# A change to a kernel

A Trainium2 kernel in Tile. Each change is traced through the code before it is run; then its result is given, and at the end why.

## The inputs

From the reference program:

~~~python
D_MODEL = 1024
BATCH = 1
SEQ = 1024
DEPTH = 1
PLE_DIM = 256
EPS = 1e-6
A_HEAD_DIM = 128
A_HEADS = (D_MODEL // 2) // A_HEAD_DIM
A_DIM = A_HEADS * A_HEAD_DIM
QKV_CONV_WIDTH = 4
CHUNK = 64
POOL_WINDOWS = (2, 4, 8, 16)
POOL_GROUPS = len(POOL_WINDOWS)
POOL_DIM = D_MODEL // 4
POOL_GROUP_DIM = POOL_DIM // POOL_GROUPS
CONV_HEADS = 4
CONV_DIM = D_MODEL // 4
CONV_WIDTH = 3
D_MIX = A_DIM + POOL_DIM + CONV_DIM
IN_SIZES = (A_DIM, A_DIM, A_DIM, A_DIM, A_HEADS, A_HEADS, POOL_DIM, CONV_DIM, CONV_DIM, CONV_DIM)
D_IN = sum(IN_SIZES)
D_FF = -(-8 * D_MODEL // (3 * 256)) * 256
kernel_name = 'hybrid_parallel_deltanet_pool_shortconv'
_drawn_inputs = setup_inputs
def setup_inputs(seed: int = 0) -> dict:
    key = jax.random.key(seed)
    ks = jax.random.split(key, 24)
    f32 = jnp.float32
    nrm = lambda k, shape, scale: jax.random.normal(k, shape, f32) * scale
    dt = jnp.exp(jax.random.uniform(ks[5], (DEPTH, A_HEADS), f32, np.log(1e-3), np.log(1e-1)))
    return {
        'x': nrm(ks[0], (BATCH, SEQ, D_MODEL), 1.0),
        'p': nrm(ks[1], (DEPTH, BATCH, SEQ, PLE_DIM), 1.0),
        'norm1_g': 1.0 + nrm(ks[2], (DEPTH, D_MODEL), 0.02),
        'w_in': nrm(ks[3], (DEPTH, D_MODEL, D_IN), D_MODEL ** -0.5),
        'conv_qkv': nrm(ks[4], (DEPTH, QKV_CONV_WIDTH, 3 * A_DIM), QKV_CONV_WIDTH ** -0.5),
        'a_log': jnp.log(jax.random.uniform(ks[6], (DEPTH, A_HEADS), f32, 1.0, 16.0)),
        'dt_bias': jnp.log(jnp.expm1(dt)),
        'onorm_g': 1.0 + nrm(ks[7], (DEPTH, A_HEAD_DIM), 0.02),
        'pool_w': nrm(ks[8], (DEPTH, POOL_GROUPS, POOL_GROUP_DIM, POOL_GROUP_DIM), POOL_GROUP_DIM ** -0.5),
        'pool_scale': 1.0 + nrm(ks[9], (DEPTH, POOL_DIM), 0.02),
        'sconv_w': nrm(ks[10], (DEPTH, CONV_WIDTH, CONV_DIM), CONV_WIDTH ** -0.5),
        'w_out': nrm(ks[11], (DEPTH, D_MIX, D_MODEL), D_MIX ** -0.5),
        'norm2_g': 1.0 + nrm(ks[12], (DEPTH, D_MODEL), 0.02),
        'w_gate': nrm(ks[13], (DEPTH, D_MODEL, D_FF), D_MODEL ** -0.5),
        'w_up': nrm(ks[14], (DEPTH, D_MODEL, D_FF), D_MODEL ** -0.5),
        'w_down': nrm(ks[15], (DEPTH, D_FF, D_MODEL), D_FF ** -0.5),
        'ple_proj': nrm(ks[16], (DEPTH, PLE_DIM, D_MODEL), PLE_DIM ** -0.5),
        'ple_gate': nrm(ks[17], (DEPTH, D_MODEL, D_MODEL), D_MODEL ** -0.5),
        'final_g': 1.0 + nrm(ks[18], (D_MODEL,), 0.02),
    }
def setup_inputs(seed=0):
    import zlib
    import numpy as np
    out = dict(_drawn_inputs(seed))
    spreads = {}
    factors = {'norm1_g': 2.87,
     'onorm_g': 89.114,
     'pool_scale': 95.486,
     'norm2_g': 14.799,
     'final_g': 24.422,
     'ple_gate': 23.8,
     'p': 8.0,
     'ple_proj': 8.0}
    for name, (base, spread) in spreads.items():
        noise = np.random.default_rng([zlib.crc32(name.encode()), seed]).standard_normal(out[name].shape)
        drawn = base * np.exp(spread * noise) if base else spread * noise
        out[name] = __import__('jax').numpy.asarray(drawn.astype(out[name].dtype))
    for name, factor in factors.items():
        out[name] = (out[name] * factor).astype(out[name].dtype)
    return out
~~~

## The kernel

This version passes the check below. Parts that the changes do not touch are left out, as marked.

~~~python
import heapq
from contextlib import ExitStack
import concourse.bass as bass
import concourse.tile as tile
from concourse import mybir
from concourse.masks import make_identity
from concourse._compat import with_exitstack
F32 = mybir.dt.float32
F32R = mybir.dt.float32r
AF = mybir.ActivationFunctionType
ALU = mybir.AluOpType
PSUM = bass.MemoryType.PSUM
DRAM = bass.MemoryType.DRAM
P = 128
S = 1024
HALF = 512
D = 1024
KT = 8
NH = 4
NT = 8
NFF = 22
EPS = 1e-6
# ... lines 23 to 28 stand in the diff
        self.now, self.seq, self.due, self.free, self.chain = 0.0, 0, [], {}, 0.0
    def left(self):
        return max(0.0, self.chain - self.now) + 0.15
    def lag(self, name):
        return max(0.0, self.free.get(name, 0.0) - self.now) + 0.05
# ... lines 34 to 36 left out
    def take(self, slots):
        for ev in slots.take():
            self.until(ev)
    def spawn(self, gen, delay=0.0):
        self.seq += 1
        heapq.heappush(self.due, (self.now + delay, self.seq, gen))
    def step(self):
        _, _, gen = heapq.heappop(self.due)
# ... lines 45 to 48 left out
        if isinstance(w, tuple):
            ev, delay = w
        elif isinstance(w, Event):
            ev, delay = w, 0.0
        else:
            ev, delay = None, w
        if ev is not None and not ev.done:
            ev.waiting.append((gen, delay))
        else:
            self.spawn(gen, max(delay, ev.at + delay - self.now if ev is not None else 0.0))
# ... lines 59 to 62 left out
    def until(self, *events):
        while not all(e.done for e in events):
            self.now = max(self.now, self.due[0][0])
# ... lines 66 to 79 stand in the diff
        fast = op in ("tensor_scalar", "tensor_copy") and "in_" not in kw
        return 0.07 + n * (0.0083 if op == "reciprocal" else 0.00052 if fast or op == "memset" else 0.00104)
    def __getattr__(self, op):
        f = getattr(self.engine, op)
        if op == "dma_start":
            return f
        def call(*a, **kw):
            fl = self.flow
            fl.chain = max(fl.free.get(self.name, 0.0), fl.now, fl.chain) + self.cost(op, a, kw)
# ... lines 89 to 91 left out
class Event:
    def __init__(self, flow, count=1):
        self.flow, self.count, self.done, self.at, self.waiting = flow, count, False, 0.0, []
    def set(self, delay=0.0):
        self.count -= 1
        self.at = max(self.at, self.flow.now + delay)
        if self.count == 0:
            self.done = True
            for gen, d in self.waiting:
                self.flow.spawn(gen, self.at - self.flow.now + d)
class Slots:
    def __init__(self, flow, n):
        self.flow, self.n, self.queue = flow, n, []
    def take(self):
        if self.n == 0:
            self.queue.append(Event(self.flow))
            yield self.queue[-1]
        else:
            self.n -= 1
    def after(self, n):
        left = [n]
        def used():
            left[0] -= 1
            if left[0] == 0:
                self.give()
        return used
    def give(self):
        if self.queue:
            self.queue.pop(0).set()
        else:
            self.n += 1
# ... lines 123 to 139 left out
):
    nc = tc.nc
    pe, sync = nc.tensor, nc.sync
    ctx.enter_context(tc.manual_schedule())
    fl = Flow()
    vec, act, pool = Engine(fl, nc.vector, "vec"), Engine(fl, nc.scalar, "act"), Engine(fl, nc.gpsimd, "pool")
    const = ctx.enter_context(tc.tile_pool(name="const", bufs=1))
    stg = ctx.enter_context(tc.tile_pool(name="stg", bufs=2))
# ... lines 148 to 163 stand in the diff
    def bank(small=False):
        if small:
            return psB.tile([P, HALF], F32, tag="dn", name=nm("dn"))
        fl.take(mm_slots)
        ps = psA.tile([P, HALF], F32, tag="mm", name=nm("mm"))
# ... lines 169 to 171 left out
        if id(ps) in held:
            held.remove(id(ps))
            mm_slots.give()
    def bc(col, n):
        return col.unsqueeze(2).broadcast_to([col.shape[0], col.shape[1], n])
    def q4(ap):
        return ap.rearrange("p (t c) -> p t c", c=P)
    def half(hf):
        return slice(hf * HALF, (hf + 1) * HALF)
# ... lines 181 to 192 left out
        vec.tensor_tensor(out=lo, in0=raw, in1=hi.bitcast(F32), op=ALU.subtract)
    def split_unit(raw, u=unit):
        hi, lo = u(F32R), u(F32R)
        split(raw, hi, lo)
        return hi, lo
# ... lines 198 to 201 left out
    class Weights:
        def __init__(self, srcs):
            self.srcs, self.raw, self.running, self.ready = list(srcs), [], [], []
        def fetch(self):
            if self.srcs and len(self.raw) < 2:
                src, kind = self.srcs.pop(0)
                raw = stg.tile([P, KT, P], F32, tag="wr", name=nm("wr"))
                sync.dma_start(out=raw, in_=src)
                self.raw.append((raw, kind))
        def split_next(self):
            raw, kind = self.raw.pop(0)
            hi, lo = w_tiles(*kind())
# ... lines 214 to 218 left out
        def prepare(self, n=1):
            for _ in range(n):
                if self.raw:
                    self.running.append(self.split_next())
                    fl.spawn(self.running[-1])
        def next(self):
            while not self.ready:
                for _ in self.running.pop(0):
                    pass
            self.running = [g for g in self.running if g.gi_frame is not None]
# ... lines 229 to 235 stand in the diff
                mm(out, lhsT, rhs, i == 0 and lhsT is wh and rhs is ah, i == n - 1 and lhsT is wl)
                c += 1
                if c % quantum == 0 or c == 3 * n:
                    fl.tick(T_R * out.shape[-1] / HALF * (quantum if c % quantum == 0 else c % quantum))
    def gemm(w, acts, order=range(KT), small=False):
        ps = bank(small)
        products(ps, [(w[0][:, k, :], w[1][:, k, :]) + acts[k] for k in order])
        return ps
# ... lines 244 to 257 stand in the diff
    w0 = [w_tiles(), w_tiles(), tuple(big(F32R).rearrange("p (k c) -> p k c", c=P) for _ in range(2))]
# ... lines 259 to 265 stand in the diff
            k, hf = divmod(len(xq), 2)
            x = unit()
            sync.dma_start(out=x, in_=xT[k, :, half(hf)])
# ... lines 269 to 275 stand in the diff
    w0_load(0, ra)
# ... lines 277 to 298 left out
    def x_proc():
        todo = {(0, 0): (0, ra, 0), (0, 1): (1, ra, 0), (1, 0): (2, ra, 0),
                (2, 0): (0, rb, 1), (2, 1): (1, rb, 1), (3, 0): (2, rb, 1)}
        for k in range(KT):
            for hf in range(2):
# ... lines 304 to 308 left out
                hi, lo = unit(F32R), unit(F32R)
                act.activation(out=hi, in_=x, func=AF.Copy, scale=g)
                sq = unit()
                act.activation(out=sq, in_=x, func=AF.Square)
                vec.scalar_tensor_tensor(out=lo, in0=x, scalar=g, in1=hi.bitcast(F32),
                                         op0=ALU.mult, op1=ALU.subtract)
                hT[hf][k] = (hi, lo)
                x_ev[k][hf].set(fl.left())
# ... lines 317 to 319 left out
                    pool.tensor_tensor(out=ssq1[hf], in0=ssq1[hf], in1=sq, op=ALU.add)
# ... lines 321 to 327 stand in the diff
            mm(ps[:, t:t + 1], ssq[:, t * P:(t + 1) * P], ones[:, 0:1], True, True)
        fl.pe(n * T_F)
        ms = const.tile([P, 4], F32, tag="ms", bufs=2, name=nm("ms"))
        vec.tensor_scalar(out=ms[:, 0:n], in0=ps[:, 0:n], scalar1=1.0 / D, scalar2=EPS,
                          op0=ALU.mult, op1=ALU.add)
        rs = const.tile([P, 4], F32, tag="rs", bufs=2, name=nm("rs"))
        pool.tensor_tensor(out=rs[:, 0:n], in0=ms[:, 0:n], in1=mhalf[:, 0:n], op=ALU.pow)
        yield fl.left()
        return rs
    def rows(rs, dg, n=4):
        for t in range(n):
            vec.tensor_scalar(out=dg[:, t * P:(t + 1) * P], in0=ident, scalar1=rs[:, t:t + 1],
                              scalar2=None, op0=ALU.mult)
        yield fl.left()
        ps = bank(True)
        mm(ps[:, 0:n * P], ones, dg[:, 0:n * P], True, True)
        fl.pe(n * T_R)
        return ps
# ... lines 346 to 352 left out
        ps = yield from rows(rs1[hf], unit())
# ... lines 354 to 357 left out
    for hf in range(2):
        fl.spawn(rstd1(hf))
    beta, ekl, egl = (small([P, NT, NH], n) for n in ("beta", "ekl", "egl"))
    gce = small([P, 2, 32], "gce")
    gc = gce[:, 0, :].rearrange("p (t h) -> p t h", h=NH)
    egc = gce[:, 1, :].rearrange("p (t h) -> p t h", h=NH)
    gc_d = scr.tile([2, NT, NH, P], F32, name="gc_d")
    w_d = scr.tile([NH, 2, P, HALF], F32, name="w_d")
    gates_done = Event(fl)
    w_done = [Event(fl, 2) for _ in range(NH)]
    def gates(ab_sb):
        yield rs_done[0]
        yield rs_done[1]
        ps = bank(True)
# ... lines 372 to 376 left out
        for hf in range(2):
# ... lines 378 to 385 left out
        vec.tensor_tensor(out=ya, in0=abt[:, :, 0:4], in1=abt[:, :, 8:12], op=ALU.add)
        vec.tensor_tensor(out=yb, in0=abt[:, :, 4:8], in1=abt[:, :, 12:16], op=ALU.add)
        vec.tensor_tensor(out=ya, in0=ya, in1=rep(V_DT), op=ALU.add)
# ... lines 389 to 393 left out
        vec.tensor_scalar(out=den, in0=un, scalar1=2.0, scalar2=None, op0=ALU.add)
        vec.reciprocal(out=den, in_=den)
        vec.tensor_tensor(out=un, in0=un, in1=den, op=ALU.mult)
        vec.tensor_tensor(out=s2, in0=un, in1=un, op=ALU.mult)
        vec.tensor_scalar(out=pol, in0=s2, scalar1=1.0 / 17.0, scalar2=None, op0=ALU.mult)
        for n in (15, 13, 11, 9, 7, 5, 3):
            vec.scalar_tensor_tensor(out=pol, in0=pol, scalar=1.0 / n, in1=s2, op0=ALU.add, op1=ALU.mult)
        vec.scalar_tensor_tensor(out=pol, in0=pol, scalar=1.0, in1=un, op0=ALU.add, op1=ALU.mult)
        vec.tensor_scalar(out=ya, in0=ya, scalar1=0.0, scalar2=None, op0=ALU.max)
        vec.scalar_tensor_tensor(out=ya, in0=pol, scalar=2.0, in1=ya, op0=ALU.mult, op1=ALU.add)
        vec.scalar_tensor_tensor(out=gg, in0=ya, scalar=-1.0,
                                 in1=ea.unsqueeze(1).broadcast_to([P, NT, NH]),
                                 op0=ALU.mult, op1=ALU.mult)
        vec.tensor_scalar(out=beta, in0=beta, scalar1=1.0, scalar2=None, op0=ALU.add)
        vec.reciprocal(out=beta, in_=beta)
        yield fl.left()
        ps = bank(True)
# ... lines 411 to 415 left out
        vec.tensor_copy(out=gce[:, 0, :], in_=ps[:, 0:32])
        vec.tensor_copy(out=gl, in_=ps[:, 32:64])
        act.activation(out=gce[:, 1, :], in_=gce[:, 0, :], func=AF.Exp)
        vec.tensor_tensor(out=ekl.rearrange("p t h -> p (t h)"), in0=gl, in1=gce[:, 0, :], op=ALU.subtract)
# ... lines 420 to 422 left out
        ps = bank(True)
# ... lines 424 to 426 left out
        vec.tensor_copy(out=gcT, in_=ps[0:64, 0:P])
        sync.dma_start(out=gc_d.rearrange("a t h c -> (a t h) c"), in_=gcT)
        gates_done.set()
        ws = []
        todo = [(h, hf) for h in range(NH) for hf in range(2)]
        for h, hf in todo:
            w = unit(shape=(P, 4, P))
# ... lines 434 to 447 stand in the diff
        def evac(ps, hf):
            yield rstd_done[1]
            yield from pre_slots.take()
            t = pre.tile([P, HALF + 3], F32, tag="pre", name=nm("pre"))
            if hf == 0:
                pool.memset(t[:, 0:3], 0.0)
            else:
                act.copy(out=t[:, 0:3], in_=prev[0][:, HALF:HALF + 3])
                used()
            vec.tensor_tensor(out=t[:, 3:], in0=ps, in1=rstdB[hf], op=ALU.mult)
            free(ps)
            prev[0] = t
            a = dst(hf)
            act.activation(out=a, in_=q4(t[:, 0:HALF]), func=AF.Copy, scale=vt[:, tap:tap + 1])
            yield fl.left()
            for i in range(1, 4):
                vec.scalar_tensor_tensor(out=a, in0=q4(t[:, i:i + HALF]),
                                         scalar=vt[:, tap + i:tap + i + 1],
                                         in1=a, op0=ALU.mult, op1=ALU.add)
                yield fl.left()
            used() if hf == 0 else pre_slots.give()
            act.activation(out=a, in_=a, func=AF.Silu)
            ready[hf].set(fl.left())
        return evac
    def z_evac(h):
        def evac(ps, hf):
            t = unit()
            vec.tensor_tensor(out=t, in0=ps, in1=rstdB[hf], op=ALU.mult)
            free(ps)
            act.activation(out=t, in_=t, func=AF.Silu)
            act.dma_start(out=zs_d[h, hf], in_=t)
            z_done[h][hf].set(fl.left() + 2.6)
            yield 0
        return evac
    def events(*shape):
# ... lines 483 to 493 stand in the diff
    zs_d = scr.tile([NH, 2, P, HALF], F32, name="zs_d")
    U = small([P, 2, NT, P], "U")
    EA = small([64, 2, NT, 64], "EA")
    pool.memset(U, 0.0)
    pool.memset(EA, 0.0)
    tmp = small([P, 144], "tmp")
    ld_d = scr.tile([2, 2, NT, 4, 32, 32], F32, name="ld_d")
    td_d = scr.tile([2, 2, 2, NT, 4, 32, 16], F32, name="td_d")
    def sumsq(ps, h, s, hf):
        for t in range(4):
            jk = one.tile([P, P], F32, tag="jk", bufs=2, name=nm("jk"))
            act.activation(out=jk, in_=ps[:, t * P:(t + 1) * P], func=AF.Square,
                           accum_out=ssk[:, h, s, hf * 4 + t:hf * 4 + t + 1])
    def transposes(src):
        ps = bank(True)
        for t in range(4):
            pe.transpose(out=ps[:, t * P:(t + 1) * P], in_=src[:, t, :], identity=ident)
        fl.pe(4 * T_T)
        return ps
    def k_prep(h, hf):
# ... lines 514 to 578 stand in the diff
        for g in range(2):
            pool.memset(Tp[64 * g:64 * g + 64].rearrange("p m i -> p (m i)")[:, 16 * g::33], 1.0)
        yield 2.5
        for g in range(2):
            sync.dma_start(out=Lp[64 * g:64 * g + 64], in_=ld_d[pr].rearrange("i t b m j -> (i t b) m j"))
        yield 3.0
        for j in range(31):
            n, c = 31 - j, j // 2 + 1
            tv = tmp[:, 0:n * c].rearrange("p (m i) -> p m i", i=c)
# ... lines 588 to 594 stand in the diff
        Eg = unit(shape=(P, 2, 2 * NT, 16))
        yield 2.2
        sync.dma_start(out=Eg, in_=td_d[pr].rearrange("g i t b m x -> (b m) g (i t) x"))
# ... lines 598 to 603 stand in the diff
            if b < 2:
# ... lines 605 to 607 left out
        for ps, b in ((xa, 0), (xb, 2)):
            lo, up = slice(32 * b, 32 * b + 32), slice(32 * b + 32, 32 * b + 64)
# ... lines 610 to 616 stand in the diff
        act.copy(out=X[64:96, :], in_=xb[64:96, :])
        yield fl.left()
        ya_, yb_ = bank(True), bank(True)
        for ps, b in ((ya_, 0), (yb_, 2)):
            lo = slice(32 * b, 32 * b + 32)
            for i in range(2):
                for t in range(NT):
                    n = (i * NT + t) * 32
                    mm(ps[lo, n:n + 32], E[lo, i, t, :], X[lo, n:n + 32], True, True)
                    if b == 0:
                        mm(ps[32:64, n:n + 32], X[lo, n:n + 32], E[lo, i, t, :], True, True)
# ... lines 628 to 630 left out
        act.mul(U[64:96, :, :, 96:128], c32(yb_[64:96, :]), -1.0)
        act.mul(U[0:32, :, :, 32:64], c32(ya_[0:32, :]), -1.0)
        act.mul(EA[32:64, :, :, 0:32], c32(ya_[32:64, :]), -1.0)
        yield fl.left()
        X2 = [Lp.rearrange("p m i -> p (m i)")[:, i * HALF:(i + 1) * HALF] for i in range(2)]
# ... lines 636 to 642 stand in the diff
        yield fl.left()
        for i in range(2):
            ps = bank(True)
            for t in range(NT):
                mm(ps[0:64, t * 64:(t + 1) * 64], EA[:, i, t, :], X2[i][0:64, t * 64:(t + 1) * 64], True, True)
# ... lines 648 to 674 stand in the diff
        St = [None, None]
        A = [[None, None], [None, None]]
        hs = (2 * pr, 2 * pr + 1)
# ... lines 678 to 683 stand in the diff
            yield vb_ev[h][0]
            yield vb_ev[h][1]
# ... lines 686 to 691 stand in the diff
            if u == 2:
                for h in hs:
                    fl.spawn(o_finish(h, hf, finish))
            vt_ = [vb[h][hf][:, u, :] for h in hs]
            if t > 0:
# ... lines 697 to 703 stand in the diff
                                             in1=vt_[i], op0=ALU.mult, op1=ALU.add)
# ... lines 705 to 709 left out
            for i in range(2):
                mm(ps[:, i * P:(i + 1) * P], U[:, i, t, :], r[i], True, True)
            vn = one.tile([P, 2, P], F32, tag="vn", bufs=2, name=nm("vn"))
# ... lines 713 to 715 left out
            So = list(St)
            if t < NT - 1:
# ... lines 718 to 720 left out
                for i, h in enumerate(hs):
                    sn = one.tile([P, P], F32, tag="st", bufs=4, name=nm("st"))
                    if t > 0:
                        vec.scalar_tensor_tensor(out=sn, in0=St[i], scalar=egl[:, t, h:h + 1],
# ... lines 725 to 727 left out
                    St[i] = sn
                fl.pe(2 * T_F)
            state = fl.chain
# ... lines 731 to 737 stand in the diff
                jk = one.tile([P, P], F32, tag="jk", bufs=2, name=nm("jk"))
                act.activation(out=jk, in_=pso[:, i * P:(i + 1) * P], func=AF.Square,
                               accum_out=osq[:, h, t:t + 1])
                act.copy(out=vt_[i], in_=pso[:, i * P:(i + 1) * P])
            fl.pe(2 * T_F)
# ... lines 743 to 756 stand in the diff
                                 op0=ALU.mult, op1=ALU.add)
        pool.tensor_tensor(out=of[:, h, sl], in0=m, in1=mhalf[:, 0:4], op=ALU.pow)
        yield fl.left()
        vec.tensor_tensor(out=vb[h][hf], in0=vb[h][hf], in1=bc(of[:, h, sl], P), op=ALU.mult)
        yield fl.left()
        ps = transposes(vb[h][hf])
        yield 0.2
        vec.scalar_tensor_tensor(out=z, in0=ps, scalar=vt[:, V_ON:V_ON + 1], in1=z,
                                 op0=ALU.mult, op1=ALU.mult)
        yield from finish(h, hf, z)
    mix = [[None] * KT, [None] * KT]
    mx_d = scr.tile([KT, 2, P, HALF], F32, name="mx_d")
    mx_ev = events(KT, 2)
    mix_done = [Event(fl, KT), Event(fl, KT)]
    in_done = events(2)
    def to_dram(k, hf, t):
        pool.dma_start(out=mx_d[k, hf], in_=t)
        mx_ev[k][hf].set(fl.left() + 2.6)
        yield 0
# ... lines 776 to 791 stand in the diff
        bufc, prod, used = {}, {}, pre_slots.after(2)
        c_ev, h_ev = events(2), events(2)
        def use_c(ps, hf):
            t = unit()
# ... lines 796 to 799 left out
        def use_h(ps, hf):
            yield from pre_slots.take()
# ... lines 802 to 833 left out
    HB = 16
    def pool_evac(c):
        xs = [None]
        n_ev = Event(fl, 2)
        def evac(ps, hf):
            if hf == 0:
                xs[0] = big()
                fl.spawn(pool_rest(c, xs, n_ev))
            vec.tensor_tensor(out=xs[0][:, half(hf)], in0=ps, in1=rstdB[hf], op=ALU.mult)
            free(ps)
            n_ev.set(fl.left())
            yield 0
        return evac
# ... lines 847 to 853 stand in the diff
        vec.tensor_tensor(out=sa[:, 1:], in0=xs[:, 1:], in1=xs[:, :S - 1], op=ALU.add)
        yield fl.left()
        sh = 2
        while sh < lv[1]:
            r = slice(0, P) if sh < lv[0] else slice(64, P)
            for a0, b0 in ((HALF, S), (sh, HALF)):
                tt = unit()
                vec.tensor_tensor(out=tt[r, 0:b0 - a0], in0=sa[r, a0:b0], in1=sa[r, a0 - sh:b0 - sh],
                                  op=ALU.add)
                vec.tensor_copy(out=sa[r, a0:b0], in_=tt[r, 0:b0 - a0])
                yield fl.left()
            sh *= 2
        first = one.tile([P, HB], F32, tag="plf", bufs=1, name=nm("plf"))
        vec.tensor_tensor(out=first, in0=sa[:, 0:HB], in1=vt[:, V_ICNT + c * HB:V_ICNT + (c + 1) * HB],
                          op=ALU.mult)
        vec.tensor_tensor(out=first, in0=first, in1=xs[:, 0:HB], op=ALU.subtract)
        vec.scalar_tensor_tensor(out=sa, in0=sa, scalar=vt[:, V_IWIN + c:V_IWIN + c + 1],
                                 in1=xs, op0=ALU.mult, op1=ALU.subtract)
        vec.tensor_copy(out=sa[:, 0:HB], in_=first)
        yield fl.left()
        for hf in range(2):
            ps = bank(True)
            mm(ps, pw_sb[:, c, :], sa[:, half(hf)], True, True)
            fl.pe(4 * T_R)
# ... lines 878 to 908 stand in the diff
    srcs += [(w_out[j], tuple) for _ in range(2) for j in range(KT)]
    for f in range(NFF):
        srcs += [(w_gate[f], tuple), (w_up[f], tuple),
                 (w_down[f].rearrange("p (j c) -> p j c", c=P), lambda: (wd, "dh", "dl"))]
    srcs += [(ple_proj[k].rearrange("p (j c) -> p j c", c=P), lambda: (wd, "dh", "dl")) for k in range(2)]
    srcs += [(ple_gate[j], tuple) for _ in PLE for j in range(KT)]
    wts = Weights(srcs)
    for h in range(NH):
        for hf in range(2):
            for f in (k_prep, q_prep, v_prep):
                fl.spawn(f(h, hf))
    for pr in range(2):
# ... lines 921 to 924 left out
    assert tuple(b for b, _, _ in blocks[:N0]) == first
# ... lines 926 to 939 left out
        for sl in blocks[b][2]:
            fl.take(sl)
        for hf in range(2):
# ... lines 943 to 948 left out
    vec.tensor_tensor(out=abw[:, :, 8:16], in0=abr, in1=abw[:, :, 0:8].bitcast(F32), op=ALU.subtract)
    ab_sb = [unit(), unit()]
    for hf in range(2):
        ps = bank(True)
        for k in range(KT):
            for i, ab in enumerate((abw, abz)):
                mm(ps[0:16, :], ab[:, k, :], hT[hf][k][i], k + i == 0, k + i == KT)
# ... lines 956 to 963 stand in the diff
        w = wts.next()
        for hf in range(2):
# ... lines 966 to 969 left out
            if blk == blocks[-1][0]:
                in_done[hf].set(0.3)
# ... lines 972 to 975 left out
    x1_ev = [Event(fl, KT), Event(fl, KT)]
    h2_ev = [Event(fl, KT), Event(fl, KT)]
# ... lines 978 to 984 stand in the diff
        vec.tensor_tensor(out=x, in0=ps, in1=xl, op=ALU.add)
        free(ps)
        xl_load(hf * KT + j + 1)
        if j == 0:
            ssq2[hf] = unit()
            act.activation(out=ssq2[hf], in_=x, func=AF.Square)
        else:
            sq = unit()
# ... lines 993 to 996 left out
    def norm2(hf):
        yield x1_ev[hf]
        rs = yield from rstd(ssq2[hf])
        ps = yield from rows(rs, unit())
        yield 0.3
        for j in range(KT):
# ... lines 1003 to 1005 left out
            h2[hf][j] = split_unit(t)
            h2_ev[hf].set(fl.left())
            yield fl.left()
    xl_load(0)
    for hf in range(2):
        fl.until(mix_done[hf])
        fl.spawn(norm2(hf))
        for j in range(KT):
            w = wts.next()
            wts.prepare()
# ... lines 1016 to 1025 stand in the diff
        vec.tensor_tensor(out=x1[hf][j], in0=ps, in1=x1[hf][j], op=ALU.add)
        yield fl.left()
        if last:
            x2[hf][j] = split_unit(x1[hf][j])
            x2_ev[hf].set(fl.left())
    def down(group, last=False):
        for hf in range(2):
            for j in range(KT):
                ps = bank(True)
                products(ps, [(w[0][:, j, :], w[1][:, j, :]) + a[hf] for w, a in group])
                fl.spawn(down_evac(ps, j, hf, last), 0.3)
    def ff_gate(ps, t):
        act.activation(out=t, in_=ps, func=AF.Silu)
        free(ps)
        yield 0
    def ff_up(ps, t, a, hf):
# ... lines 1042 to 1066 stand in the diff
            fl.spawn(ff_gate(ps, ts_[hf]), 0.3)
            if hf == 0:
                wts.prepare()
        wu = wts.next()
        for hf in range(2):
            ps = gemm(wu, h2[hf])
            fl.spawn(ff_up(ps, ts_[hf], a, hf), 0.3)
# ... lines 1074 to 1079 left out
        group.append((wdn, a))
    fl.spawn(p_proc())
    wts.prepare(2)
    fl.tick(2.0)
# ... lines 1084 to 1090 stand in the diff
        vec.tensor_tensor(out=t[:, 0:n], in0=t[:, 0:n], in1=pp[:, 0:n], op=ALU.mult)
        x = x1[hf][j][:, r]
        vec.tensor_tensor(out=x, in0=t[:, 0:n], in1=x, op=ALU.add)
        yield fl.left()
        if j == 0:
            ssq.append(t)
# ... lines 1097 to 1101 left out
        ev.set(fl.left())
    fin = Event(fl, len(PLE))
    def norm3(hf, r, ssq, ev):
# ... lines 1105 to 1111 stand in the diff
            vec.scalar_tensor_tensor(out=x, in0=x, scalar=vt[:, V_FG + j:V_FG + j + 1], in1=ps[:, 0:n],
                                     op0=ALU.mult, op1=ALU.mult)
            sync.dma_start(out=outT[j, :, half(hf)][:, r], in_=x)
            yield fl.left()
        fin.set()
    pw = [wts.next(), wts.next()]
    def embed(hf, r, j):
        ps = bank(True)
        products(ps[:, 0:r.stop - r.start],
                 [(pw[k][0][:, j, :], pw[k][1][:, j, :]) + tuple(a[:, r] for a in pH[hf][k]) for k in range(2)])
# ... lines 1122 to 1125 left out
    for i, (hf, r, j) in enumerate(steps):
        if j == 0:
            ssq, ev = [], Event(fl, KT)
# ... lines 1129 to 1132 left out
        ps = bank()
# ... lines 1134 to 1139 left out
def layout(inputs):
# ... lines 1141 to 1144 left out
    def blocks(w):
# ... lines 1146 to 1177 left out
def kernel(**inputs):
# ... lines 1179 to 1183 left out
    for name, arr in layout(inputs).items():
        arrays[f"in_{name}_dram"] = arr
        args.append(nc.dram_tensor(f"in_{name}_dram", arr.shape, mybir.dt.from_np(arr.dtype),
                                   kind="ExternalInput").ap())
    args.append(nc.dram_tensor("out_0_dram", (KT, P, S), F32, kind="ExternalOutput").ap())
# ... lines 1189 to 1193 left out
~~~

## The check

Each version is built for the chip and then run in the instruction-level simulator with its race detector on. The run must end, and the outputs must be finite and agree with the reference within bounds. A version can fail by a data race, a semaphore race, a deadlock, NaN or inf, wrong values, a read of memory that it has not written, or a refusal by the build. The simulator fills memory that was never written with NaN and refuses most reads of bytes that still belong to an earlier tile. Tile gives a tile its slot at its first write; tiles of one tag take their slots in the order in which the code first writes them, while other ready work may be reordered; a deadlock over slots is found when the kernel is built. The race detector takes semaphore waits and drains, with what follows from them, as order. Queue order serves between TensorE's matmuls and transposes, except in the row-tile case below; on another engine it does not order a compute instruction's write after an earlier compute instruction's read, whatever the distance. It also counts as data races, when nothing orders them, two engines on one PSUM bank and 32-partition quadrant, reads included; two matmuls from different row tiles of one tiling mode into one bank and quadrant; and two Pool instructions in which different Q7 cores both read or both write the same 16 partitions, the cores being counted from each operand's start partition. A wait on an engine's compute instruction covers its earlier compute instructions. Most reads of SBUF or PSUM bytes last written under another tensor's name are refused, padding included.

## Change 1, to the kernel above

~~~diff
--- before.py
+++ after.py
@@ -23,6 +23,7 @@
 V_N1, V_N2, V_FG, V_TAP, V_STAP, V_PS, V_ON = 0, 8, 16, 24, 72, 78, 80
 V_IWIN, V_ICNT, V_ALOG, V_DT = 81, 83, 115, 119
 NV = 123
+SPILL = (2, 3)
 T_R, T_F, T_T, T_32, T_64 = 0.216, 0.223, 0.115, 0.045, 0.1
 class Flow:
     def __init__(self):
@@ -66,14 +67,17 @@
             self.step()
 class Engine:
     def __init__(self, flow, engine, name):
-        self.flow, self.engine, self.name = flow, engine, name
+        self.flow, self.engine, self.name, self.table = flow, engine, name, None
     def cost(self, op, a, kw):
         out = kw.get("out", a[0] if a else None)
         n = 1
         for d in out.shape[1:]:
             n *= d
         if self.name == "act":
-            return 0.08 + 0.00083 * n + 0.1 * sum(not isinstance(kw.get(k, 0.0), float) for k in ("scale", "bias")) \
+            table, extra = kw.get("func"), 0.0
+            if table in (AF.Exp, AF.Silu, AF.Sigmoid) and table != self.table:
+                self.table, extra = table, 1.3
+            return extra + 0.08 + 0.00083 * n + 0.1 * sum(not isinstance(kw.get(k, 0.0), float) for k in ("scale", "bias")) \
                 + 0.1 * ("accum_out" in kw)
         if self.name == "pool":
             return 0.25 + (0.142 if kw.get("op") == ALU.pow else 0.001) * n
@@ -148,16 +152,15 @@
     psA = ctx.enter_context(tc.tile_pool(name="psA", bufs=3, space=PSUM))
     psB = ctx.enter_context(tc.tile_pool(name="psB", bufs=5, space=PSUM))
     scr = ctx.enter_context(tc.tile_pool(name="scr", bufs=1, space=DRAM))
-    gen = ctx.enter_context(tc.tile_pool(name="gen", bufs=49))
-    ldx = ctx.enter_context(tc.tile_pool(name="ldx", bufs=1))
+    gen = ctx.enter_context(tc.tile_pool(name="gen", bufs=68))
     uid = [0]
     def nm(s):
         uid[0] += 1
         return f"{s}_{uid[0]}"
     def unit(dtype=F32, shape=(P, HALF)):
         return gen.tile(list(shape), dtype, tag="u", name=nm("u"))
-    def load(src, tag, pool_, shape=(P, HALF)):
-        t = pool_.tile(list(shape), F32, tag=tag, name=nm(tag))
+    def load(src):
+        t = unit(shape=tuple(src.shape))
         sync.dma_start(out=t, in_=src)
         return t
     mm_slots, held = Slots(fl, 3), set()
@@ -229,7 +232,7 @@
             return self.ready.pop(0)
     def mm(out, lhsT, rhs, start, stop):
         pe.matmul(out=out, lhsT=lhsT, rhs=rhs, start=start, stop=stop)
-    def products(out, terms, quantum=6):
+    def products(out, terms, quantum=3):
         n, c = len(terms), 0
         for i, (wh, wl, ah, al) in enumerate(terms):
             for lhsT, rhs in ((wh, ah), (wh, al), (wl, ah)):
@@ -244,14 +247,9 @@
     ph1 = ctx.enter_context(ExitStack())
     one = ph1.enter_context(tc.tile_pool(name="one", bufs=1))
     pre = ph1.enter_context(tc.tile_pool(name="pre", bufs=3))
-    ldz = ph1.enter_context(tc.tile_pool(name="ldz", bufs=4))
-    kq_slots, ldw_slots, pre_slots = Slots(fl, 9), Slots(fl, 3), Slots(fl, 3)
+    big_slots, pre_slots = Slots(fl, 3), Slots(fl, 3)
     def big(dtype=F32):
-        return one.tile([P, S], dtype, tag="kq", bufs=9, name=nm("kq"))
-    def load_wt(src):
-        t = one.tile(list(src.shape), F32, tag="ldw", bufs=3, name=nm("ldw"))
-        sync.dma_start(out=t, in_=src)
-        return t
+        return one.tile([P, S], dtype, tag="big", bufs=3, name=nm("big"))
     def small(shape, name):
         return one.tile(list(shape), F32, name=name)
     N0 = 3
@@ -259,7 +257,7 @@
     raw0 = [stg.tile([P, KT, P], F32, tag="wr", name=nm("wr")) for _ in range(2)]
     raw0.append(big().rearrange("p (k c) -> p k c", c=P))
     for _ in range(3):
-        fl.take(kq_slots)
+        fl.take(big_slots)
     xq = []
     def x_load():
         if len(xq) < 16:
@@ -269,7 +267,7 @@
             xq.append(x)
     def w0_load(b, r):
         sync.dma_start(out=raw0[b][:, r], in_=w_in[first[b], :, r])
-    first = (4, 0, 5)
+    first = (4, 5, 6)
     abr = small([P, KT, 8], "abr")
     ra, rb = slice(0, 4), slice(4, 8)
     sync.dma_start(out=vt, in_=vecs)
@@ -321,7 +319,7 @@
                 x_done[hf].set(fl.left())
                 x_load()
                 yield fl.lag("act")
-        kq_slots.give()
+        big_slots.give()
     def rstd(ssq, n=4):
         ps = bank(True)
         for t in range(n):
@@ -434,14 +432,18 @@
             sync.dma_start(out=w, in_=gc_d[0, hf * 4:hf * 4 + 4, h, :].partition_broadcast(P))
             ws.append(w)
         yield 4.5
-        for (h, hf), w in zip(todo, ws):
-            for t in range(4):
-                vec.tensor_scalar(out=w[:, t, :], in0=w[:, t, :], scalar1=gc[:, hf * 4 + t, h:h + 1],
-                                  scalar2=None, op0=ALU.subtract)
-            act.activation(out=w, in_=w, func=AF.Abs)
-            act.activation(out=w, in_=w, func=AF.Exp, scale=-1.0)
-            act.dma_start(out=q4(w_d[h, hf]), in_=w)
-            w_done[h].set(fl.left() + 2.6)
+        for pr in range(2):
+            batch = list(zip(todo, ws))[4 * pr:4 * pr + 4]
+            for (h, hf), w in batch:
+                for t in range(4):
+                    vec.tensor_scalar(out=w[:, t, :], in0=w[:, t, :], scalar1=gc[:, hf * 4 + t, h:h + 1],
+                                      scalar2=None, op0=ALU.subtract)
+                act.activation(out=w, in_=w, func=AF.Abs)
+                yield fl.lag("act")
+            for (h, hf), w in batch:
+                act.activation(out=w, in_=w, func=AF.Exp, scale=-1.0)
+                act.dma_start(out=q4(w_d[h, hf]), in_=w)
+                w_done[h].set(fl.left() + 2.6)
             yield fl.left()
     def conv_evac(tap, dst, ready):
         prev, used = [None], pre_slots.after(2)
@@ -483,11 +485,14 @@
         if len(shape) == 1:
             return [Event(fl) for _ in range(shape[0])]
         return [events(*shape[1:]) for _ in range(shape[0])]
-    kq = [[None, None] for _ in range(NH)]
+    kT = [[None, None] for _ in range(NH)]
+    qT = [[None, None] for _ in range(NH)]
     vv = [[None, None] for _ in range(NH)]
     vb = [[None, None] for _ in range(NH)]
     kk_ = [[None, None] for _ in range(NH)]
-    L, L_ev = [None] * NH, [Event(fl) for _ in range(NH)]
+    L = [[None, None] for _ in range(NH)]
+    kk_d = scr.tile([NH, 2, P, HALF], F32, name="kk_d")
+    kk_done = [[Event(fl) for _ in range(2)] for _ in range(NH)]
     k_ev, q_ev, v_ev, l_ev, vb_ev, q2_ev, z_done = (events(NH, 2) for _ in range(7))
     ssk = small([P, NH, 2, NT], "ssk")
     bt2, cfr, cfv, osq, of = (small([P, NH, NT], n) for n in ("bt2", "cfr", "cfv", "osq", "of"))
@@ -514,65 +519,65 @@
         yield gates_done
         yield k_ev[h][hf]
         sl = slice(hf * 4, hf * 4 + 4)
-        ps = transposes(kq[h][hf][:, :, 0, :])
+        ps = transposes(kT[h][hf])
         sumsq(ps, h, 0, hf)
-        kk_[h][hf] = unit(shape=(P, 4, P))
-        vec.tensor_tensor(out=kk_[h][hf], in0=q4(ps), in1=bc(ekl[:, sl, h], P), op=ALU.mult)
-        yield fl.left()
-        rk = one.tile([P, 4], F32, tag="rk", bufs=3, name=nm("rk"))
+        kk = unit(shape=(P, 4, P))
+        vec.tensor_tensor(out=kk, in0=q4(ps), in1=bc(ekl[:, sl, h], P), op=ALU.mult)
+        yield fl.left()
+        if h in SPILL:
+            sync.dma_start(out=q4(kk_d[h, hf]), in_=kk)
+            kk_done[h][hf].set(2.6)
+        else:
+            kk_[h][hf] = kk
+        rk = one.tile([P, 4], F32, tag="rk", bufs=8, name=nm("rk"))
         vec.tensor_scalar(out=rk, in0=ssk[:, h, 0, sl], scalar1=EPS, scalar2=None, op0=ALU.add)
         pool.tensor_tensor(out=rk, in0=rk, in1=mhalf[:, 0:4], op=ALU.pow)
         yield w_done[h]
-        yield from ldw_slots.take()
-        w = load_wt(q4(w_d[h, hf]))
+        w = load(q4(w_d[h, hf]))
         yield 2.7
         vec.tensor_tensor(out=cfv[:, h, sl], in0=rk, in1=beta[:, sl, h], op=ALU.mult)
         vec.tensor_tensor(out=bt2[:, h, sl], in0=cfv[:, h, sl], in1=rk, op=ALU.mult)
         vec.scalar_tensor_tensor(out=cfr[:, h, sl], in0=bt2[:, h, sl], scalar=-1.0, in1=egc[:, sl, h],
                                  op0=ALU.mult, op1=ALU.mult)
-        if hf == 0:
-            yield from kq_slots.take()
-            L[h] = big().rearrange("p (t c) -> p t c", c=P)
-            L_ev[h].set()
-        yield L_ev[h]
+        L[h][hf] = unit(shape=(P, 4, P))
         ps = bank(True)
         for t in range(4):
-            mm(ps[:, t * P:(t + 1) * P], kq[h][hf][:, t, 0, :], kq[h][hf][:, t, 0, :], True, True)
+            mm(ps[:, t * P:(t + 1) * P], kT[h][hf][:, t, :], kT[h][hf][:, t, :], True, True)
         fl.pe(4 * T_F)
         yield 0.3
         for t in range(4):
-            vec.scalar_tensor_tensor(out=L[h][:, hf * 4 + t, :], in0=ps[:, t * P:(t + 1) * P],
+            vec.scalar_tensor_tensor(out=L[h][hf][:, t, :], in0=ps[:, t * P:(t + 1) * P],
                                      scalar=bt2[:, h, hf * 4 + t:hf * 4 + t + 1],
                                      in1=w[:, t, :], op0=ALU.mult, op1=ALU.mult)
-        ldw_slots.give()
         l_ev[h][hf].set(fl.left())
     def q_prep(h, hf):
         yield q_ev[h][hf]
-        ps = transposes(kq[h][hf][:, :, 1, :])
+        ps = transposes(qT[h][hf])
         sumsq(ps, h, 1, hf)
         q2_ev[h][hf].set(fl.left())
     def v_prep(h, hf):
         yield v_ev[h][hf]
         yield l_ev[h][hf]
         ps = transposes(vv[h][hf])
-        vb[h][hf] = unit(shape=(P, 4, P))
+        vb[h][hf] = vv[h][hf]
         vec.tensor_tensor(out=vb[h][hf], in0=q4(ps), in1=bc(cfv[:, h, hf * 4:hf * 4 + 4], P),
                           op=ALU.mult)
         vb_ev[h][hf].set(fl.left())
     u_ev = events(2)
+    scan_done, sub_done, late = events(2), events(2), events(2)
     def pair_solve(pr):
         yield k_ev[2 * pr][0]
-        yield from kq_slots.take()
+        yield from big_slots.take()
         Lt = [None, None]
         Lp = None
         for i in range(2):
             h = 2 * pr + i
-            yield l_ev[h][0]
-            yield l_ev[h][1]
             Lt[i] = L[h]
-            for b in range(4):
-                sync.dma_start(out=ld_d[pr, i, :, b].rearrange("t m j -> m t j"),
-                               in_=L[h][32 * b:32 * b + 32, :, 32 * b:32 * b + 32])
+            for hf in range(2):
+                yield l_ev[h][hf]
+                for b in range(4):
+                    sync.dma_start(out=ld_d[pr, i, 4 * hf:4 * hf + 4, b].rearrange("t m j -> m t j"),
+                                   in_=L[h][hf][32 * b:32 * b + 32, :, 32 * b:32 * b + 32])
         Lp = big().rearrange("p (m i) -> p m i", i=32)
         Tp = unit(shape=(P, 32, 16))
         pool.memset(Tp, 0.0)
@@ -588,7 +593,10 @@
             vec.tensor_tensor(out=tv, in0=Lp[:, j + 1:, j:j + 1].broadcast_to([P, n, c]),
                               in1=Tp[:, j:j + 1, 0:c].broadcast_to([P, n, c]), op=ALU.mult)
             vec.tensor_tensor(out=Tp[:, j + 1:, 0:c], in0=Tp[:, j + 1:, 0:c], in1=tv, op=ALU.subtract)
-            yield fl.left()
+            if j % 2:
+                yield fl.left()
+        sub_done[pr].set()
+        yield fl.left()
         E = unit(shape=(P, 2, NT, 32))
         for g in range(2):
             sync.dma_start(out=td_d[pr, g].rearrange("i t b m x -> (i t b) m x"), in_=Tp[64 * g:64 * g + 64])
@@ -598,6 +606,8 @@
         yield 2.8
         act.copy(out=E.rearrange("p i t (x g) -> p (i t) g x", g=2), in_=Eg.rearrange("p g n x -> p n g x"))
         yield fl.left()
+        if pr > 0:
+            yield scan_done[pr - 1]
         for b in range(4):
             r = slice(32 * b, 32 * b + 32)
             vec.transpose(out=U[r, :, :, 32 * b:32 * b + 32], in_=E[r])
@@ -610,7 +620,7 @@
             for i in range(2):
                 for t in range(NT):
                     n = (i * NT + t) * 32
-                    mm(ps[lo, n:n + 32], Lt[i][up, t, lo], U[up, i, t, up], True, True)
+                    mm(ps[lo, n:n + 32], Lt[i][t // 4][up, t % 4, lo], U[up, i, t, up], True, True)
         fl.pe(32 * T_32)
         X = unit()
         act.copy(out=X[0:32, :], in_=xa[0:32, :])
@@ -636,7 +646,7 @@
         for i in range(2):
             ps = bank(True)
             for t in range(NT):
-                mm(ps[0:64, t * 64:(t + 1) * 64], Lt[i][64:128, t, 0:64], U[64:128, i, t, 64:128], True, True)
+                mm(ps[0:64, t * 64:(t + 1) * 64], Lt[i][t // 4][64:128, t % 4, 0:64], U[64:128, i, t, 64:128], True, True)
             act.copy(out=X2[i][0:64, :], in_=ps[0:64, :])
             fl.pe(8 * T_64)
             yield 0.1
@@ -648,27 +658,25 @@
             act.mul(U[0:64, i, :, 64:128], ps[0:64, :].rearrange("p (t c) -> p t c", c=64), -1.0)
             fl.pe(8 * T_64)
             yield 0.1
-        for _ in range(3):
-            kq_slots.give()
+        big_slots.give()
         u_ev[pr].set(fl.left())
     def att(h, hf, out):
-        yield from ldw_slots.take()
-        yield from ldw_slots.take()
-        w = load_wt(q4(w_d[h, hf]))
-        er = load_wt(gc_d[1, hf * 4:hf * 4 + 4, h, :].partition_broadcast(P))
+        if h in SPILL:
+            yield kk_done[h][hf]
+            kk_[h][hf] = load(q4(kk_d[h, hf]))
+        w = load(q4(w_d[h, hf]))
+        er = load(gc_d[1, hf * 4:hf * 4 + 4, h, :].partition_broadcast(P))
         yield 2.5
         ps = bank(True)
         for t in range(4):
-            mm(ps[:, t * P:(t + 1) * P], kq[h][hf][:, t, 0, :], kq[h][hf][:, t, 1, :], True, True)
+            mm(ps[:, t * P:(t + 1) * P], kT[h][hf][:, t, :], qT[h][hf][:, t, :], True, True)
         fl.pe(4 * T_F)
         yield 0.3
         at = unit(shape=(P, 4, P))
         vec.tensor_tensor(out=at, in0=q4(ps), in1=w, op=ALU.mult)
         pool.affine_select(out=at, in_=at, pattern=[[0, 4], [1, P]], compare_op=ALU.is_ge,
                            fill=0.0, base=0, channel_multiplier=-1)
-        vec.tensor_tensor(out=kq[h][hf][:, :, 1, :], in0=kq[h][hf][:, :, 1, :], in1=er, op=ALU.mult)
-        ldw_slots.give()
-        ldw_slots.give()
+        vec.tensor_tensor(out=qT[h][hf], in0=qT[h][hf], in1=er, op=ALU.mult)
         out[hf] = at
     o_ev = events(NH, 2)
     def pair_scan(pr, finish):
@@ -678,6 +686,9 @@
         for h in hs:
             yield q2_ev[h][0]
             yield q2_ev[h][1]
+        yield sub_done[pr]
+        if pr > 0:
+            yield late[pr - 1]
         for i in range(2):
             yield from att(hs[i], 0, A[i])
         for h in hs:
@@ -686,6 +697,8 @@
         yield u_ev[pr]
         for t in range(NT):
             hf, u = t // 4, t % 4
+            if t == 5:
+                late[pr].set()
             if t == 2:
                 for i in range(2):
                     fl.spawn(att(hs[i], 1, A[i]), 0.2 + 1.5 * i)
@@ -697,7 +710,7 @@
                 ps = bank(True)
                 r = []
                 for i, h in enumerate(hs):
-                    mm(ps[:, i * P:(i + 1) * P], kq[h][hf][:, u, 0, :], St[i], True, True)
+                    mm(ps[:, i * P:(i + 1) * P], kT[h][hf][:, u, :], St[i], True, True)
                 for i, h in enumerate(hs):
                     r.append(one.tile([P, P], F32, tag="r", bufs=3, name=nm("r")))
                     vec.scalar_tensor_tensor(out=r[i], in0=ps[:, i * P:(i + 1) * P], scalar=cfr[:, h, t:t + 1],
@@ -731,7 +744,7 @@
             pso = bank(True)
             for i, h in enumerate(hs):
                 if t > 0:
-                    mm(pso[:, i * P:(i + 1) * P], kq[h][hf][:, u, 1, :], So[i], True, False)
+                    mm(pso[:, i * P:(i + 1) * P], qT[h][hf][:, u, :], So[i], True, False)
                     fl.pe(T_F)
                 mm(pso[:, i * P:(i + 1) * P], A[i][hf][:, u, :], vn[:, i, :], t == 0, True)
             for i, h in enumerate(hs):
@@ -743,14 +756,15 @@
             if u == 3:
                 for h in hs:
                     o_ev[h][hf].set(fl.left())
-                    kq_slots.give()
+            if t == NT - 1:
+                scan_done[pr].set()
             yield max(0.0, state - fl.now) + 0.15
     def o_finish(h, hf, finish):
         yield z_done[h][hf]
-        z = load(zs_d[h, hf], "ldz", ldz)
+        z = load(zs_d[h, hf])
         yield o_ev[h][hf]
         sl = slice(hf * 4, hf * 4 + 4)
-        m = one.tile([P, 4], F32, tag="om", bufs=4, name=nm("om"))
+        m = one.tile([P, 4], F32, tag="om", bufs=8, name=nm("om"))
         vec.tensor_scalar(out=m, in0=ssk[:, h, 1, sl], scalar1=EPS, scalar2=EPS * P,
                           op0=ALU.add, op1=ALU.mult)
         vec.scalar_tensor_tensor(out=m, in0=osq[:, h, sl], scalar=1.0 / P, in1=m,
@@ -776,16 +790,13 @@
     def to_mix(k, hf, t):
         yield in_done[hf]
         mix[hf][k] = split_unit(t)
-        if k not in (2, 3, 7):
-            ldw_slots.give()
         mix_done[hf].set(fl.left())
     def reload():
         for hf in range(2):
             yield in_done[hf]
             for k in (4, 5, 6, 0, 1):
                 yield mx_ev[k][hf]
-                yield from ldw_slots.take()
-                t = load_wt(mx_d[k, hf])
+                t = load(mx_d[k, hf])
                 fl.spawn(to_mix(k, hf, t), 2.6)
                 yield fl.left()
     def sconv_evacs(c, finish):
@@ -847,7 +858,7 @@
     def pool_rest(c, xs, n_ev):
         yield n_ev
         xs = xs[0]
-        yield from kq_slots.take()
+        yield from big_slots.take()
         sa = big()
         lv = (2, 4) if c == 0 else (8, 16)
         vec.tensor_copy(out=sa[:, 0:1], in_=xs[:, 0:1])
@@ -878,31 +889,29 @@
             t = unit()
             act.activation(out=t, in_=ps, func=AF.Copy, scale=vt[:, V_PS + c:V_PS + c + 1])
             yield from to_dram(4 + c, hf, t)
-        kq_slots.give()
-        kq_slots.give()
+        big_slots.give()
+        big_slots.give()
     def mk_dst(kind, h):
+        to = {"k": kT, "q": qT, "v": vv}[kind]
         def dst(hf):
-            if kind == "v":
-                vv[h][hf] = unit(shape=(P, 4, P))
-                return vv[h][hf]
-            if kind == "k":
-                kq[h][hf] = big().rearrange("p (t a c) -> p t a c", a=2, c=P)
-            return kq[h][hf][:, :, 0 if kind == "k" else 1, :]
+            to[h][hf] = unit(shape=(P, 4, P))
+            return to[h][hf]
         return dst
     PLE = ((0, 0, HALF), (1, 0, HALF // 2), (1, HALF // 2, HALF))
     blocks = []
+    def qkv(kind, h):
+        b0, ev = {"k": (4, k_ev), "q": (0, q_ev), "v": (8, v_ev)}[kind]
+        blocks.append((b0 + h, conv_evac(V_TAP + (b0 + h) * 4, mk_dst(kind, h), ev[h]), ()))
+    for h in range(NH):
+        qkv("k", h)
+    for h in range(NH):
+        blocks.append((12 + h, z_evac(h), ()))
     for pr in range(2):
-        for h in (2 * pr, 2 * pr + 1):
-            for kind, b0, ev in (("k", 4, k_ev), ("q", 0, q_ev)):
-                blocks.append((b0 + h, conv_evac(V_TAP + (b0 + h) * 4, mk_dst(kind, h), ev[h]),
-                               (kq_slots, kq_slots) if kind == "k" else ()))
-        for h in (2 * pr, 2 * pr + 1):
-            blocks.append((8 + h, conv_evac(V_TAP + (8 + h) * 4, mk_dst("v", h), v_ev[h]), ()))
-        if pr == 0:
-            for h in range(NH):
-                blocks.append((12 + h, z_evac(h), ()))
-    for c in range(2):
-        blocks.append((16 + c, pool_evac(c), (kq_slots,)))
+        for kind in ("q", "v"):
+            for h in (2 * pr, 2 * pr + 1):
+                qkv(kind, h)
+        c = pr
+        blocks.append((16 + c, pool_evac(c), (big_slots,)))
         ec, eh, eb = sconv_evacs(c, to_dram if c == 0 else to_mix)
         blocks += [(20 + c, ec, ()), (22 + c, eh, ()), (18 + c, eb, ())]
     srcs = [(w_in[b], tuple) for b, _, _ in blocks[N0:]]
@@ -956,8 +965,8 @@
             fl.tick(2 * T_R)
         act.copy(out=ab_sb[hf][0:16, :], in_=ps[0:16, :])
     fl.spawn(gates(ab_sb), 0.6)
-    kq_slots.give()
-    kq_slots.give()
+    big_slots.give()
+    big_slots.give()
     for n, (blk, evac, slots) in enumerate(blocks[N0:]):
         for sl in slots:
             fl.take(sl)
@@ -978,7 +987,7 @@
     xl_ = []
     def xl_load(n):
         if n < 2 * KT:
-            xl_.append(load(xT[n % KT, :, half(n // KT)], "ldx", ldx))
+            xl_.append(load(xT[n % KT, :, half(n // KT)]))
     def out_evac(ps, j, hf):
         xl = xl_.pop(0)
         x = x1[hf][j] = unit()
@@ -1016,10 +1025,7 @@
             ps = gemm(w, mix[hf], order=korder)
             fl.spawn(out_evac(ps, j, hf), 0.3)
     ph1.close()
-    gen2 = ctx.enter_context(tc.tile_pool(name="gen2", bufs=22))
     wd = ctx.enter_context(tc.tile_pool(name="wd", bufs=4))
-    def unit2(dtype=F32):
-        return gen2.tile([P, HALF], dtype, tag="u2", name=nm("u2"))
     x2 = [[None] * KT, [None] * KT]
     x2_ev = [Event(fl, KT), Event(fl, KT)]
     def down_evac(ps, j, hf, last):
@@ -1042,25 +1048,21 @@
         vec.tensor_tensor(out=t, in0=ps, in1=t, op=ALU.mult)
         free(ps)
         yield fl.left()
-        a[hf] = split_unit(t, unit2)
+        a[hf] = split_unit(t)
     pH = [[None, None], [None, None]]
     def p_proc():
-        ps_ = [[load_unit2(pT[k, :, half(hf)]) for k in range(2)] for hf in range(2)]
+        ps_ = [[load(pT[k, :, half(hf)]) for k in range(2)] for hf in range(2)]
         yield 3.0
         for hf in range(2):
             for k in range(2):
-                pH[hf][k] = split_unit(ps_[hf][k], unit2)
+                pH[hf][k] = split_unit(ps_[hf][k])
                 yield fl.left()
         p_ev.set()
-    def load_unit2(src):
-        t = unit2()
-        sync.dma_start(out=t, in_=src)
-        return t
     p_ev = Event(fl)
     group = []
     for f in range(NFF):
         wg = wts.next()
-        ts_, a = [unit2(), unit2()], [None, None]
+        ts_, a = [unit(), unit()], [None, None]
         for hf in range(2):
             fl.until(h2_ev[hf])
             ps = gemm(wg, h2[hf])
@@ -1084,7 +1086,7 @@
     down(group, last=True)
     def gate_evac(ps, pp, j, hf, r, ssq, ev):
         n = r.stop - r.start
-        t = unit2()
+        t = unit()
         act.activation(out=t[:, 0:n], in_=ps[:, 0:n], func=AF.Sigmoid)
         free(ps)
         yield fl.left()
@@ -1105,7 +1107,7 @@
         n = r.stop - r.start
         yield ev
         rs = yield from rstd(ssq[0], n // P)
-        ps = yield from rows(rs, unit2(), n // P)
+        ps = yield from rows(rs, unit(), n // P)
         yield 0.1
         for j in range(KT):
             x = x1[hf][j][:, r]
~~~

### Trace

1. Hunks in order.
- `SPILL = (2, 3)`; `Engine.table` adds 1.3 per ACT table switch; `quantum=3`. All three move emission order only.
- `gen` goes from 49 to 68 bufs; `ldx` goes; `load` draws tag "u".
- `ldz`, "kq" (9) and "ldw" (3) go; tag "big" has 3 slots, counted by `big_slots`.
- `first = (4, 5, 6)`; the gives are renamed.
- `gates`: Abs, then Exp, in batches of four.
- `kT`, `qT`, `L` become units; new DRAM tile `kk_d`, events `kk_done`.
- `k_prep`: heads 2 and 3 spill `kk`; "rk" has 8 bufs.
- `v_prep` writes `vb` over `vv`.
- `pair_solve`: `ld_d` stored per half; `sub_done`; wait on `scan_done`; one give.
- `att` reloads `kk`; `pair_scan` waits on `sub_done`, `late`.
- `o_finish`, `to_mix`, `reload`, `pool_rest`: loads, "om" 8 bufs, slot calls.
- `blocks` is reordered; `gen2` goes; `unit2` becomes `unit`.

2. Does SBUF fit? KiB per partition while `ph1` is open. Before: gen 98, ldx 2, ldz 8, kq 36, ldw 6 = 150. After: gen 136, big 12 = 148, plus five more "rk" and four more "om" tiles of 16 bytes each before padding. After `ph1.close()`, gen grows 38 and gen2's 44 and ldx's 2 go. Both phases end at or below the old totals.

3. Are 68 units enough after `ph1`? The old 49 + 22 + 1 = 72 slots become 68. Live in the FFN: `x1` 16, `h2` 2×8×2 = 32, which is 48 and agrees with the old 49. The remaining 20 carry `ts_` (2) and `a` (4 per group member). The flush size of `group` is in left-out lines 1074 to 1079. At the end `p_proc` takes 4 + 8 and `x2` takes 32, while `h2` has had its last read. Nothing printed exceeds 68.

4. Units in the input phase. `hT` 32 and the two `rstdB` stay until the last block. With the four k blocks first, `kT` holds 8: 42. `gates` holds eight `w` until their stores to `w_d`: 50. `k_prep` holds `kk` for heads 0, 1 (4) and `L` for all heads (8): 54 once the gate tiles are gone. Block q0, q1, v0, v1 add 8: 62. `Tp`, `E`, `Eg`, `X` come and go, and pair 1 keeps `E` until `scan_done[0]`. `att(·,0)` adds `w`, `er`, `at`. That is the mid-60s, more if the sconv units overlap. `L[0]`, `L[1]` free at the end of `pair_solve(0)`. A slot wait deadlocks only if the release sits behind it. The count is close and the printed lines do not settle it.

5. `big_slots` by hand. Start 3; three takes cover `w0[2]` hi and lo and `raw0[2]`: 0. `x_proc` gives 1; `pair_solve(0)` takes it after `k_ev[0][0]`, or queues ahead of `pair_solve(1)`. After the gate matmuls two gives serve both solves, leaving 1. The main loop's `fl.take` for block 16 gets it. `pool_rest(0)` queues until `pair_solve(0)` gives; that needs only `l_ev` of k blocks, all issued earlier. `pool_rest(0)` gives 2. Block 17 takes one, after q2, q3, v2, v3. `pool_rest(1)` takes the other. `pair_solve(1)` gives after `scan_done[0]`. At most three tiles are live, matching `bufs=3`.

6. Can the event chain stall? `scan_done[0]` needs `q2_ev`, `vb_ev` of heads 0, 1, `sub_done[0]`, `u_ev[0]`, all fed by blocks before block 16. `late[0]` is set at `t == 5` of that scan. Pair 1 waits on pair 0 only. `o_finish` is a separate generator, so `to_mix` waiting on `in_done` does not hold the scan. The order k, k, k gives `blocks[:3]` = 4, 5, 6, which equals `first`; the prologue's evacs for these are left out.

7. Shared `U` and `EA`, indexed `[:, i]`, not by pair. Pair 1 overwrites `U` only after `yield scan_done[pr - 1]`. That is set at `t == NT - 1`, after the last `mm(..., U[:, i, t, :], r[i], ...)` is emitted, so Tile sees read then write on one tile. `tmp` serves both substitution loops; its write `out=tv` and its read `in1=tv` are emitted adjacent, before any yield. The `EA` writes all come after the same wait.

8. In-place `vb`. `transposes(vv[h][hf])` reads four slices on TensorE into `ps`; the VectorE write `out=vb[h][hf]` reads that `ps` and writes the same tile name. Tile tracks the write-after-read. `vv` has no other printed reader. `qT` is scaled by `er` in `att` after `q_prep`'s transposes (`q2_ev` for both halves) and after the `kT`·`qT` matmuls; values match the old code.

9. Spill. `kk_d[h, hf]` is written by `sync.dma_start(out=q4(kk_d[h, hf]), in_=kk)` and read after `yield kk_done[h][hf]`. The Trainium skill, DMA: Bandwidth & Descriptors, states that one queue does not order two DMAs; the order comes from Tile's dependency on the pool tile `kk_d`, with the write emitted first. All 512 columns are written.

10. Is `kk_[h][1]` or `A[i][1]` used before `att(·,1)` fills it? It is spawned at `t == 2` with delay 0.2 or 1.7, then yields 2.5 and 0.3, with `fl.pe(4 * T_F)` between them: `out[hf] = at` lands at least about 5.4 later for `i = 1`. First use is at `t == 4`. `kk_done` was set long before, so the spill adds no delay; `kk_` is assigned at 1.7. The `ldw_slots` waits are gone, which makes `att` earlier. Each trip chains matmul, vector, matmul, copy, matmul, vector costs. Lines 686 to 697 hold no wait for `att(·,1)`; a `None` operand would break the build.

11. Indices. `ld_d[pr, i, 4*hf:4*hf+4, b]` as `m t j` is [32, 4, 32], matching `L[h][hf][32b:32b+32, :, 32b:32b+32]`; hf 0 covers t 0–3, hf 1 covers 4–7. `Lt[i] = L[h]` is the list, filled by then; t = 5 gives `[1][up, 1, lo]`, t = 7 gives `[1][.., 3, ..]`. `batch` for pr 1 is `todo[4:8]`, heads 2, 3; `w_done[h]` counts 2 and gets 2. `load` shapes are (P, 4, P) or (P, HALF), 2 KiB each.

12. PSUM tag "dn", 5 slots. All eight `k_prep` can be ready at `gates_done`. Each releases its transposed bank after `sumsq` and the `kk` multiply, emitted with no yield between. The second bank is held over `yield 0.3` only. Eight "rk" bufs cover eight `k_prep` parked on `w_done`. Readers follow their writers closely on every queue.

13. `sconv_evacs(c, ...)` in the diff context is now inside the `pr` loop with `c = pr`; c 0 goes to DRAM, c 1 to `to_mix`. `reload` covers k 4, 5, 6, 0, 1; with 2, 3, 7 direct, `mix_done` gets 8. `to_mix` tiles wait for `in_done[hf]`, when `hT[hf]` frees 16 units.

14. Weighing. No fault is certain. The possible ones rank: a slot deadlock on tag "u" at build (steps 3, 4), then the timing in step 10. The riskiest new access is pair 1's write to `U`, closed by `yield scan_done[pr - 1]`. The forecast is a pass, with deadlock as the main alternative.

Verdict before the run: it passes the check (chance of passing: 60 in 100).

### Result

The version deadlocked.

~~~text
DeadlockException: Deadlock detected!
Tile u_314_1942 (needed by I-2004, InstTensorCopy from kernel.py::94) is waiting for a slot of tag 'u' of pool 'gen' (bufs=68); all of that tag's slots are held by u_100_502, u_102_507, u_104_512, u_109_565, u_112_617, u_118_669, u_135_733, u_141_748, u_147_766, u_156_825, u_165_880, u_167_897, u_211_1162, u_213_1171, u_215_1182, u_217_1191, u_234_1303, u_240_1362, u_245_1406, u_24_162, u_250_1445, u_252_1454, u_254_1465, u_256_1474, u_25_163, u_266_1535, u_268_1570, u_273_1592, u_287_1670, u_28_175, u_297_1738, u_29_176, u_302_1790, u_315_1945, u_319_1954, u_321_1984, u_322_1988, u_323_1990,  [cut]
Tile wr_333_2101 (needed by I-2102, InstDMACopy from kernel.py::212) is waiting for a slot of tag 'wr' of pool 'stg' (bufs=2); all of that tag's slots are held by wr_308_1881, wr_324_1995.
If the tiles on a line above must be live at the same time, raise bufs= for their tag or give some of them another tag.
  line 1191, in kernel: with tile.TileContext(nc) as tc:
~~~

## Trying a fix

Step 4 left this count open. The message's u_314 is E of pair 0: `Eg` is u_315, and the TensorCopy I-2004 is the copy from `Eg` into E. The list is cut; by stamps, the 68 holders likely are 32 of `hT`, 2 `rstdB`, 8 `kT`, 8 `L`, 4 `kk`, 8 q and v tiles, pair 1's `Tp`, `Eg`, one sconv tile, and u_321, u_322, u_323 (`at`, `w`, `er`). E makes 69. Moving `kT`, `qT`, `L` and the loads into tag "u", with all k blocks first, set it off. Pair 1's `L` and `Tp` wait idle for pair 0's scan. A repair must hold those back, and also lower the next peak at `t == 2`: spill all `kk`, and load `z` after `o_ev`.

~~~diff
--- before.py
+++ after.py
@@ -24,5 +24,5 @@
 V_IWIN, V_ICNT, V_ALOG, V_DT = 81, 83, 115, 119
 NV = 123
-SPILL = (2, 3)
+SPILL = (0, 1, 2, 3)
 T_R, T_F, T_T, T_32, T_64 = 0.216, 0.223, 0.115, 0.045, 0.1
 class Flow:
@@ -534,4 +534,6 @@
         pool.tensor_tensor(out=rk, in0=rk, in1=mhalf[:, 0:4], op=ALU.pow)
         yield w_done[h]
+        if h > 1:
+            yield scan_done[0]
         w = load(q4(w_d[h, hf]))
         yield 2.7
@@ -762,6 +764,6 @@
     def o_finish(h, hf, finish):
         yield z_done[h][hf]
+        yield o_ev[h][hf]
         z = load(zs_d[h, hf])
-        yield o_ev[h][hf]
         sl = slice(hf * 4, hf * 4 + 4)
         m = one.tile([P, 4], F32, tag="om", bufs=8, name=nm("om"))
~~~

At E's copy four `L`, one `Tp` and at least two `kk` units are gone, leaving about 62 of 68. At `t == 2` the count is 60 plus the sconv and pool units, partly in left-out lines. `scan_done[0]` needs only heads 0 and 1, so the wait closes no cycle, and `big_slots` still balances at three. The risks are a later peak with pair 1's `w` and `L`, and the 68 slots in the FFN, which this deadlock may have hidden. Chance of passing: 62 in 100.

The patched version passed the check.

The pass confirms a shortage of "u" slots; the patched version was not run on a chip. It cures the fault for the check but over-orders: pair 1's solve no longer overlaps pair 0's scan. "A repair must hold those back" is too strong: by the try's count, which is inferred because the message is cut, spilling all `kk` alone would bring this peak from 69 to 67. `Tp` did not "wait idle": its loop ran without `scan_done`. At `t == 2` spilling saves nothing.

## Why change 1 failed

Tiles that are live together must fit `bufs`; that rule comes from the message. Tile serves the first writes of one tag in the order of the code, so no later "u" tile can take a slot ahead of E. Which instruction holds back each holder's release is not printed. In the kernel before change 1, `kq_slots.take()` and `ldw_slots.take()` held back k, q, `L`, `w` and `er` until a release was emitted. `unit()` has no such guard.

On a chip. The build stops while the instructions are being ordered, so no program exists and nothing reaches a chip.

The trace in hindsight. Step 4 visited the right place and left the sum open: "`Tp`, `E`, `Eg`, `X` come and go" and "That is the mid-60s". Step 5 had already found "two gives serve both solves", so tiles of both solves can be live at once, and `yield sub_done[pr]` lets `att` start in that same window. From the step's own 62, `E` and `Eg` of one solve, `Tp` of the other, three `att` tiles and one sconv unit give 62 + 2 + 1 + 3 + 1 = 69.

The step also never added q2, q3, v2, v3, eight more units that no wait ties to `scan_done[0]`. "A slot wait deadlocks only if the release sits behind it" was stated but never tested against the removed `take()` calls. Step 14 then forecast a pass with this count unsettled. Step 1 was wrong that `SPILL` moves emission order only: it decides which `kk` tiles keep a "u" slot.

Step 3's "Nothing printed exceeds 68" omitted the last group's `a` tiles. The patched version keeps those lines and builds. It also keeps the delays of `att(·,1)` that step 10 weighed, and passes the check.

To carry over. When a change merges tags that `Slots.take()` guarded into one unguarded tag under `manual_schedule`, add up the worst overlap that the event waits permit, counting the short-lived tiles of every concurrent generator. If that bound exceeds `bufs`, ask whether some holder's release can be reached without the waiting write. Where none can, the build deadlocks; where this cannot be settled, count the deadlock as a serious risk.
